# A change to a kernel

A Trainium2 kernel in raw Bass. Each change is traced through the code before it is run; then its result is given, and at the end why.

## The inputs

From the reference program:

~~~python
D_MODEL = 1024
BATCH = 1
SEQ = 256
DEPTH = 2
N_MIXERS = 2
N_META = 16
D_FF = 2816
CONV_WIDTH = 3
HEAD_DIM = 64
V_DIM = 2 * HEAD_DIM
N_HEADS = D_MODEL // (2 * HEAD_DIM)
ROT_DIM = HEAD_DIM // 4
ROPE_THETA = 500000.0
Q_BLOCK = 128
FRONT_PAD = Q_BLOCK - N_META
N_CONV_LAYERS = (DEPTH + N_MIXERS - 1) // N_MIXERS
N_ATTN_LAYERS = DEPTH // N_MIXERS
NORM_EPS = 1e-6
SUBLN_EPS = 1e-5
NEG_INF = -1e30
DEPTH_2 = 1
HEAD_DIM_2 = 128
DSA_HEADS = 4
MOBA_HEADS = 4
IDX_HEADS = 8
IDX_DIM = 64
DSA_TOPK_MAX = 256
MOBA_BLOCK = 256
MOBA_TOPK = 3
D_FF_2 = -(-8 * D_MODEL // 768) * 256
ROPE_THETA_2 = 10000.0
EPS = 1e-6
NEG = -1e30
DSA_Q_BLOCK = 128
MOBA_Q_BLOCK = 32
DSA_W = DSA_HEADS * HEAD_DIM_2
MOBA_W = MOBA_HEADS * HEAD_DIM_2
IN_SIZES = (DSA_W, DSA_W, DSA_W, IDX_HEADS * IDX_DIM, IDX_DIM, IDX_HEADS,
            MOBA_W, MOBA_W, MOBA_W, D_MODEL, D_MODEL)
IN_W = sum(IN_SIZES)
N_MOD = 6
_drawn_inputs = setup_inputs
def setup_inputs(seed=0):
    out = dict(first_inputs(seed))
    for name, value in second_inputs(seed + 1).items():
        if name != "x":
            out[name + "_2"] = value
    return out
def setup_inputs(seed=0):
    import zlib
    import numpy as np
    out = dict(_drawn_inputs(seed))
    spreads = {}
    factors = {'attn_subln_g': 4.648,
     'ln_ffn2': 3.121,
     'b_mod_2': 3.16,
     'g_mix_norm_2': 8.0,
     'g_ffn_norm_2': 6.875,
     'g_q_dsa_2': 8.0,
     'g_k_dsa_2': 8.0,
     'g_q_moba_2': 8.0,
     'g_k_moba_2': 8.0}
    for name, (base, spread) in spreads.items():
        noise = np.random.default_rng([zlib.crc32(name.encode()), seed]).standard_normal(out[name].shape)
        drawn = base * np.exp(spread * noise) if base else spread * noise
        out[name] = __import__('jax').numpy.asarray(drawn.astype(out[name].dtype))
    for name, factor in factors.items():
        out[name] = (out[name] * factor).astype(out[name].dtype)
    return out
~~~

## The kernel

This version passes the check below. Parts that the changes do not touch are left out, as marked.

~~~python
import math
from contextlib import ExitStack
import numpy as np
import concourse.bass as bass
from concourse import mybir
F32, F32R, BF16 = mybir.dt.float32, mybir.dt.float32r, mybir.dt.bfloat16
ACT = mybir.ActivationFunctionType
ALU = mybir.AluOpType
AX = mybir.AxisListType
P = 128
D = 1024
KT = D // P
SEQ, META = 256, 16
# ... lines 14 to 16 left out
UNIT = 2048
RING = 4
GROUP = 4
NEG = -1e30
TAKEN = -3e38
# ... lines 22 to 24 left out
TOPK = min(256, SEQ // 4)
IDX_SCALE = (IDX_HEADS ** -0.5) * (64 ** -0.5)
MOD_UNITS = 24
MOD_PARTS = 4
MOD_PER = MOD_UNITS // MOD_PARTS
V_LN = 0
# ... lines 31 to 33 left out
V_GFFN = V_GMIX + 8
V_GQK = V_GFFN + 8
# ... lines 36 to 38 left out
V_ALL = V_LAM + 4
# ... lines 40 to 42 left out
    def __init__(self, plan, name, units, tiles, tokens, k_outer, quad_banks=False, tail=False):
        self.name, self.units, self.tiles, self.T = name, units, tiles, tokens
        self.u0, self.t0 = plan["u"], plan["t"]
# ... lines 46 to 70 left out
    def evicted(self, t):
        return t - self.e_shift
    def bank(self, t):
        return (t - self.t0) % 4 if self.quad else t % 8
def build(nc, w_units, mod_units, x_in, vectors, constants, tables2, out):
    ctx = ExitStack()
    with ctx:
# ... lines 78 to 83 left out
        def stage(name, key, units, tiles, tokens, k_outer, quad=False):
# ... lines 85 to 122 left out
        def at(name, offset, shape, dt=F32):
# ... lines 124 to 134 left out
        KB = 1024
        qkv2 = {n: at(n, i * 4 * KB, [P, 4, SEQ]) for i, n in enumerate(("q_a", "k_a"))}
        v_a = at("v_a", 8 * KB, [P, 2, HEADS2, P])
        qkv2["q_b"] = at("q_b", 16 * KB, [P, 4, SEQ])
        qkv2["k_b"] = at("k_b", 20 * KB, [P, 4, SEQ])
        v_b = at("v_b", 24 * KB, [P, 2, HEADS2, P])
        v2_T = at("v2_T", 12 * KB, [P, 4, SEQ])
        qi = at("qi", 28 * KB, [P, 4, SEQ])
        gates = at("gates", 32 * KB, [P, 16, SEQ])
        work1 = at("work1", 48 * KB, [P, 4, SEQ])
        work2 = at("work2", 52 * KB, [P, 4, SEQ])
        tab = at("tab", 56 * KB, [P, 4, SEQ])
        o2_hi = at("o2_hi", 0, [P, 8, SEQ], F32R)
# ... lines 148 to 168 left out
        ki = norm_part("ki", 0, [P, SEQ])
        wi_T = norm_part("wi_T", KB, [P, SEQ])
        score = norm_part("score", 2 * KB, [P, 2, SEQ])
        pT2 = norm_part("pT2", 2 * KB, [P, 4, P])
        sel = norm_part("sel", 4 * KB, [P, 2, SEQ], BF16)
        vec = sb("vec", [P, V_ALL])
# ... lines 175 to 181 left out
        head_col = sb("head_col", [P, 16])
# ... lines 183 to 185 left out
        wi = sb("wi", [P, 2, 8])
        top8 = sb("top8", [P, 8])
        ones, ident = con[:, C_ONES:C_ONES + P], con[:, C_IDENT:C_IDENT + P]
        rot1, rot2, rot_i = (con[:, c:c + P] for c in (C_ROT1, C_ROT2, C_ROTI))
        cos1, sin1 = con[:, C_COS1:C_COS1 + TOK], con[:, C_SIN1:C_SIN1 + TOK]
        ps = ctx.enter_context(nc.psum_tensor("ps", [P, 8, 512], F32))
# ... lines 192 to 194 left out
        S = {n: sem(n) for n in (
            "hi_ready", "lo_ready", "weights_used", "tile_done", "tile_evicted",
            "x_hi_ready", "x_ready", "act_in_ready", "a_hi_ready", "a_ready", "silu_done",
            "sq_ready", "sq_used", "sumsq_ready", "stats_done", "std_ready", "rstd_columns", "rstd_spread", "rstd_kept", "f_ready",
            "h_ready", "full_ready", "head_columns", "head_spread",
            "silu_c_ready", "mod_used", "mod_psum", "mod_evicted", "setup_done", "lam_in", "lam_sums", "lam_exp",
# ... lines 201 to 207 stand in the diff
                self.n = {}
            def up(self, name, k=1):
                self.n[name] = self.n.get(name, 0) + k
                return self.n[name]
            def now(self, name):
                return self.n.get(name, 0)
        def used_wait(eng, u):
            if u >= RING:
# ... lines 216 to 221 stand in the diff
        @block.sync
        def _(sp):
# ... lines 224 to 231 left out
        def _(gp):
            gp.dma_start(h[:, :, :], x_in).then_inc(inputs_loaded, 16)
            gp.dma_start(vec[:, :], vectors).then_inc(inputs_loaded, 16)
# ... lines 235 to 242 left out
            gp.wait_ge(S["mod_evicted"], MOD_PARTS)
            gp.dma_start(tab[:, :, :], tables2).then_inc(tables_loaded, 16)
        @block.tensor
        def _(pe):
# ... lines 247 to 259 left out
                pe.wait_ge(S["tile_evicted"], n + shift)
            def group(st, g, xs, i=0, x_base=None, bank_busy=None, between=None):
# ... lines 262 to 379 left out
            def bank7_free():
                for name, n in (("v_stored", c.now("turned")), ("rotation_read", c.now("rotated")),
                                ("head_std", c.now("head_sums")), ("act_in_ready", I0["qkv"] + c.now("head_spread"))):
                    if n:
                        pe.wait_ge(S[name], n)
# ... lines 385 to 387 left out
                pe.wait_ge(S["tile_evicted"], qkv.evicted(qkv.t0 + GROUP * (V_GROUP[g] + 1)))
# ... lines 389 to 394 left out
                pe.wait_ge(S["tile_evicted"], qkv.evicted(qkv.t0 + GROUP * (QK_GROUP[g] + 1)))
# ... lines 396 to 430 left out
            def head_sums(squares, bank):
                for n in range(8):
                    ins = pe.matmul(ps[:, bank, n:n + 1], squares[:, n // 2, (n % 2) * P:(n % 2) * P + P], ones[:, 0:1],
                                    start=True, stop=True)
                ins.then_inc(S["head_sums"], 1)
                c.up("head_sums")
            def head_spread(heads, banks):
                pe.wait_ge(S["head_columns"], c.now("head_sums"))
                for h, bank in zip(heads, (b for b in banks for _ in range(2))):
                    for half in range(2):
                        n = 2 * h + half
                        ins = pe.matmul(ps[:, bank, (n % 4) * P:(n % 4) * P + P],
                                        head_col[:, 8 + n:9 + n].broadcast_to([P, P]), ident, start=True, stop=True)
                ins.then_inc(S["head_spread"], 1)
                c.up("head_spread")
# ... lines 446 to 509 left out
            w_in = stages["w_in"]
# ... lines 511 to 513 left out
            def small_group():
                u = w_in.u0
                pe.wait_ge(S["lo_ready"], u + 1)
                for k in range(KT):
                    pe.wait_ge(S["x_ready"], X0["w_in"] + k + 1)
                    for m in range(2):
                        if k == 0:
                            wait_bank(w_in, w_in.t0 + m)
                        ins = three_pass(ps[:, m, 0:SEQ], u % RING, (k * 2 + m) * P, x_hi[:, k, 0:SEQ],
# ... lines 523 to 558 stand in the diff
                    pe.matmul(ps[:, 4 + comp, 0:n], q[:, head, P * qt:P * qt + P], k[:, head, 0:n],
                              start=True, stop=False)
# ... lines 561 to 644 stand in the diff
            stats(SEQ, side_bank(stages["up", 4]))
# ... lines 646 to 648 left out
        def _(dve):
            c = Count()
            nxt = [0]
            def chain(ins):
                ins.then_inc(S["vec_chain"], 1)
                dve.wait_ge(S["vec_chain"], c.up("vec_chain"))
# ... lines 655 to 658 left out
            def split_to(u_end):
                while nxt[0] < min(u_end, n_units):
                    low_part(nxt[0])
                    nxt[0] += 1
            def low_half(half):
                u, cols = nxt[0], slice(half * UNIT // 2, (half + 1) * UNIT // 2)
                if half == 0:
                    dve.wait_ge(S["hi_ready"], u + 1)
                ins = dve.tensor_tensor(w_lo[:, u % RING, cols], raw[:, u % RING, cols],
                                        w_hi[:, u % RING, cols].bitcast(F32), ALU.subtract)
                if half == 1:
                    ins.then_inc(S["lo_ready"], 1)
                    nxt[0] += 1
            def bcast(row, T, n=2):
                return row[:, 0:T].unsqueeze(1).broadcast_to([P, n, T])
# ... lines 674 to 682 left out
                    dve.tensor_tensor(gate, ps[:, b:b + 2, 0:T], bcast(rstd, T), ALU.mult).then_inc(S["tile_evicted"], 2)
                else:
                    dve.tensor_copy(gate, ps[:, b:b + 2, 0:T]).then_inc(S["tile_evicted"], 2)
                dve.wait_ge(S["tile_done"], t + 4 + 8 * i)
                if n < 4:
                    dve.tensor_tensor(up, ps[:, b + 2:b + 4, 0:T], bcast(rstd, T), ALU.mult).then_inc(S["tile_evicted"], 2)
                else:
                    dve.tensor_copy(up, ps[:, b + 2:b + 4, 0:T]).then_inc(S["tile_evicted"], 2)
                dve.wait_ge(S["tile_evicted"], st.evicted(t + 4) + 8 * i)
# ... lines 692 to 880 left out
                                          ALU.mult).then_inc(S["tile_evicted"], 2)
                    dve.wait_ge(S["tile_evicted"], conv.evicted(t + 4))
# ... lines 883 to 904 left out
                                          ALU.mult).then_inc(S["tile_evicted"], 2)
                        dve.wait_ge(S["tile_evicted"], conv.evicted(t + 2 + 2 * q))
# ... lines 907 to 927 left out
            def evict4(st, g, dst, T, scaled):
                t = st.t0 + GROUP * g + (4 if st.name == "w_in" else 0)
                dve.wait_ge(S["tile_done"], t + 4)
                if scaled:
                    ins = dve.tensor_tensor(dst, ps[:, 0:4, 0:T], bcast(rstd, T, 4), ALU.mult)
                else:
                    ins = dve.tensor_copy(dst, ps[:, 0:4, 0:T])
                ins.then_inc(S["tile_evicted"], 4)
                dve.wait_ge(S["tile_evicted"], st.evicted(t + 4))
            def maxima(n, scale):
                s = c.now("scored")
                c.up("scored")
                col = small[:, s % 4, :]
                dve.wait_ge(S["scored"], s + 1)
                chain(dve.tensor_reduce(col[:, 0:2], ps[:, 4:6, 0:n], AX.X, ALU.max))
                dve.tensor_scalar(col[:, 2:4], col[:, 0:2], -scale, None, ALU.mult).then_inc(S["max_ready"], 1)
            def factors():
                s = c.now("weights_ready")
                c.up("weights_ready")
                col = small[:, s % 4, :]
                dve.wait_ge(S["probs_ready"], 2 * s + 2)
                chain(dve.reciprocal(col[:, 6:8], col[:, 4:6]))
                return col
            def soften(n, scale):
                maxima(n, scale)
                return factors()
# ... lines 954 to 968 left out
                dve.tensor_tensor(turned, ps[:, 7, 0:TOK], sin1, ALU.mult).then_inc(S["rotation_read"], 1)
                dve.tensor_tensor(x, x, cos1, ALU.mult).then_inc(S["vec_chain"], 1)
# ... lines 971 to 973 left out
            def head_roots():
                dve.wait_ge(S["head_std"], c.up("head_std"))
                dve.reciprocal(head_col[:, 8:16], head_col[:, 0:8]).then_inc(S["head_columns"], 1)
# ... lines 977 to 1074 left out
            mod_work = mod_part(3)
            gate_up(3, mod_work)
# ... lines 1077 to 1191 stand in the diff
                dve.tensor_tensor(o2_lo[:, heads, :], f[:, heads, 0:SEQ], o2_hi[:, heads, :].bitcast(F32),
                                  ALU.subtract).then_inc(S["a_ready"], 4)
            dsa, moba, w_out = stages["br_dsa"], stages["br_moba"], stages["w_out"]
            split_to(end_of(dsa) + 3)
            dve.wait_ge(S["gate_ready"], 4)
            for m in range(0, 8, 2):
                t = dsa.t0 + m
                dve.wait_ge(S["tile_done"], t + 2)
                dve.tensor_tensor(gates[:, m:m + 2, :], ps[:, t % 8:t % 8 + 2, 0:SEQ], gates[:, m:m + 2, :],
                                  ALU.mult).then_inc(S["tile_evicted"], 2)
            split_to(end_of(moba) + 3)
            for m in range(0, 8, 2):
# ... lines 1204 to 1208 left out
                dve.tensor_tensor(x, ps[:, t % 8:t % 8 + 2, 0:SEQ], gates[:, 8 + m:10 + m, :],
                                  ALU.mult).then_inc(S["tile_evicted"], 2)
                dve.wait_ge(S["tile_evicted"], moba.evicted(t + 2))
                dve.tensor_tensor(x, x, gates[:, m:m + 2, :], ALU.add).then_inc(S["act_in_ready"], 1)
                dve.wait_ge(S["a_hi_ready"], e + 1)
# ... lines 1214 to 1225 left out
        def _(act):
# ... lines 1227 to 1234 left out
            def split_to(u_end):
                while nxt[0] < min(u_end, n_units):
                    high_part(nxt[0])
                    nxt[0] += 1
# ... lines 1239 to 1241 left out
                act.wait_ge(S["tile_evicted"], st.evicted(t + 2) + 8 * i)
# ... lines 1243 to 1262 left out
            def square(m, src, T):
                if m >= 2:
                    act.wait_ge(S["sq_used"], c.now("sq_used") + max(1, m - 2))
                act.activation(sq[:, m % 2, 0:T], src, ACT.Square).then_inc(S["sq_ready"], 1)
            def root(T, bank):
                act.wait_ge(S["stats_done"], c.up("stats_done"))
                n = 2 if T == 2 * P else 3
                act.activation(std_col[:, 0:n], ps[:, bank, 0:n], ACT.Sqrt, bias=eps[:, 0:1], scale=1.0 / D)\
                   .then_inc(S["std_ready"], 1)
# ... lines 1272 to 1278 stand in the diff
                    act.wait_ge(S["tile_done"], st.t0 + m + 1)
                    if normed:
                        square(m, sums, T)
                    act.activation(f[:, m, 0:T], sums, ACT.Copy).then_inc(S["f_ready"], 1)
# ... lines 1283 to 1288 stand in the diff
                    if update:
                        act.wait_ge(S["h_ready"], c.up("h_ready"))
# ... lines 1291 to 1295 left out
                if full:
                    root(T, bank)
                    for m in range(8):
                        act.wait_ge(S["full_ready"], c.up("full_ready"))
                        act.activation(x_hi[:, m, 0:T], f[:, m, 0:T], ACT.Copy).then_inc(S["x_hi_ready"], 1)
# ... lines 1301 to 1303 left out
            def ln(layer, which):
                at_col = V_LN + 8 * (6 * layer + which)
# ... lines 1306 to 1309 left out
            act.activation(silu_c[:, :], vec[:, V_C:V_C + 8], ACT.Silu).then_inc(S["silu_c_ready"], 1)
# ... lines 1311 to 1326 left out
            up1, up2, qkv, up3, w_in = (stages["up", 1], stages["up", 2], stages["qkv"], stages["up", 3], stages["w_in"])
# ... lines 1328 to 1335 left out
            def soften(n, scale):
                s = c.now("scored")
                c.up("scored")
                col = small[:, s % 4, :]
                act.wait_ge(S["max_ready"], s + 1)
                if s:
                    act.wait_ge(S["weights_ready"], s)
                for comp in range(2):
                    act.activation(pair_a[:, comp, 0:n], ps[:, 4 + comp, 0:n], ACT.Exp, bias=col[:, 2 + comp:3 + comp],
                                   scale=scale, accum_out=col[:, 4 + comp:5 + comp]).then_inc(S["probs_ready"], 1)
# ... lines 1346 to 1374 left out
            def split():
                split_to(nxt[0] + 1)
# ... lines 1377 to 1440 left out
            subln_hi(3)
            tail(stages["attn_out"], up3, ln(1, 4), bank=side_bank(up3))
# ... lines 1443 to 1506 stand in the diff
                   .then_inc(S["gate_ready"], 1)
            dsa, moba = stages["br_dsa"], stages["br_moba"]
            split_to(end_of(dsa) + 3)
            split_to(end_of(moba) + 3)
            for m in range(0, 8, 2):
                x = (pair_a, pair_b)[m // 2 % 2][:, :, 0:SEQ]
                act.wait_ge(S["act_in_ready"], I0["br"] + m // 2 + 1)
                act.activation(z_hi[:, m:m + 2, :], x, ACT.Copy).then_inc(S["a_hi_ready"], 1)
# ... lines 1515 to 1523 left out
def _constants():
# ... lines 1525 to 1538 left out
    def table(tokens, dim, theta, block):
# ... lines 1540 to 1542 left out
        cos, sin = np.ones((P, tokens), f32), np.zeros((P, tokens), f32)
# ... lines 1544 to 1552 left out
def _layout(a):
    def grouped(w):
        k, m = w.shape
        return w.reshape(k // 512, 4, P, m // 512, 512).transpose(3, 0, 2, 1, 4).reshape(-1, P, UNIT)
# ... lines 1557 to 1561 left out
        return grouped(pairs(w, [s for g in range(FT // 2) for s in (256 * g, FF + 256 * g)]))
    units = []
    for i in range(2):
# ... lines 1565 to 1570 left out
        else:
            w = a["attn_w_qkv"][0]
            v = 2 * D
            units += [grouped(pairs(w, [0, D, v, v + 256, 256, D + 256, 512, D + 512, v + 512, v + 768, 768, D + 768])),
                      k_outer(a["attn_w_o"][0])]
        units += [gate_up(a["ffn2_w_gu"][i]), k_outer(a["ffn2_w_down"][i])]
    w = a["w_in_2"][0]
# ... lines 1578 to 1584 stand in the diff
    x = np.concatenate([a["meta_tokens"], a["x"][0]], axis=0).reshape(TOK, KT, P).transpose(2, 1, 0)
    def columns(v):
        return v.reshape(-1, P).T
    cols = []
# ... lines 1589 to 1596 left out
    return np.concatenate(units, axis=0), mod_units, x, np.concatenate(cols, axis=1)
# ... lines 1598 to 1611 left out
~~~

## The check

Each version is built for the chip and then run in the instruction-level simulator with its race detector on. The run must end, and the outputs must be finite and agree with the reference within bounds. A version can fail by a data race, a semaphore race, a deadlock, NaN or inf, wrong values, a read of memory that it has not written, or a refusal by the build. The simulator fills memory that was never written with NaN and refuses most reads of bytes that still belong to an earlier tile. The race detector takes semaphore waits and drains, with what follows from them, as order. Queue order serves between TensorE's matmuls and transposes, except in the row-tile case below; on another engine it does not order a compute instruction's write after an earlier compute instruction's read, whatever the distance. It also counts as data races, when nothing orders them, two engines on one PSUM bank and 32-partition quadrant, reads included; two matmuls from different row tiles of one tiling mode into one bank and quadrant; and two Pool instructions in which different Q7 cores both read or both write the same 16 partitions, the cores being counted from each operand's start partition. A wait on an engine's compute instruction covers its earlier compute instructions. Most reads of SBUF or PSUM bytes last written under another tensor's name are refused, padding included.

## Change 1, to the kernel above

~~~diff
--- before.py
+++ after.py
@@ -201,7 +201,7 @@
             "turned", "v_stored", "rotated", "rotation_read", "normed_heads", "roped", "qk_ready",
             "head_sq", "head_sums", "head_std",
             "scored", "max_ready", "probs_ready", "weights_ready", "p_turned", "pT_ready", "pv_done", "o_evicted",
-            "idx_scored", "idx_relu", "idx_used", "w_turned", "wi_ready", "sel_ready", "gate_ready",
+            "idx_scored", "idx_relu", "idx_used", "sel_ready", "gate_ready",
             "vec_chain")}
         class Count:
             def __init__(self):
@@ -216,6 +216,7 @@
                 name, n = used_by[u - RING]
                 eng.wait_ge(S[name], n)
         QK_GROUP, V_GROUP = (0, 2, 3, 5), (1, 4)
+        V_GROUP2 = (1, 4)
         def end_of(st):
             return st.u0 + st.units
         block = ctx.enter_context(nc.Block())
@@ -523,36 +524,65 @@
                                          x_lo[:, k, 0:SEQ], k == 0, k == KT - 1)
                         if k == KT - 1:
                             ins.then_inc(S["tile_done"], 2)
-            def rotate(matrix, src, tiles, bank):
-                if tiles == 1:
-                    ins = pe.matmul(ps[:, bank, 0:SEQ], matrix, src[:, :], start=True, stop=True)
-                else:
-                    for m in range(2):
-                        ins = pe.matmul(ps[:, bank + m, :], matrix, src[:, 2 * m:2 * m + 2, :], start=True, stop=True)
+            def bank7_free():
+                for name, n in (("v_stored", c.now("turned")), ("rotation_read", c.now("rotated")),
+                                ("head_std", c.now("head_sums")), ("normed_heads", c.now("head_spread") - 4),
+                                ("o_evicted", c.now("pv_done"))):
+                    if n:
+                        pe.wait_ge(S[name], n)
+            def key_and_weights():
+                pe.wait_ge(S["mod_evicted"], 4)
+                bank7_free()
+                pe.wait_ge(S["tile_evicted"], w_in.evicted(w_in.t0 + GROUP))
+                pe.matmul(ps[:, 7, 0:SEQ], rot_i, ki[:, :], start=True, stop=True)
+                for qt in range(2):
+                    ins = pe.transpose(ps[:, 7, SEQ + qt * P:SEQ + (qt + 1) * P], wi_T[:, qt * P:(qt + 1) * P], ident)
                 ins.then_inc(S["rotated"], 1)
-                c.up("roped")
-            def idx_scores(qt, batch):
+                c.up("rotated")
+            def rotate(matrix, src, r):
+                bank7_free()
+                pe.matmul(ps[:, 7, :], matrix, src[:, 2 * r:2 * r + 2, :], start=True, stop=True).then_inc(S["rotated"], 1)
+                c.up("rotated")
+            def rotate_qi(r):
+                pe.wait_ge(S["tile_evicted"], w_in.evicted(w_in.t0 + GROUP * 2))
+                rotate(rot_i, qi, r)
+            def idx_scores(r):
+                qt, heads = ((0, range(8)), (1, range(4)), (1, range(4, 8)))[r]
                 n = P * (qt + 1)
-                if c.now("idx_scored"):
-                    pe.wait_ge(S["idx_relu"], c.now("idx_scored"))
-                for b in range(4):
-                    i = 4 * batch + b
+                pe.wait_ge(S["roped"], 3)
+                if r:
+                    pe.wait_ge(S["idx_relu"], r)
+                for b, i in enumerate(heads):
                     rows = slice(64 * (i % 2), 64 * (i % 2) + 64)
-                    ins = pe.matmul(ps[:, 4 + b, 0:n], qi[rows, i // 2, P * qt:P * qt + P], ki[rows, 0:n],
-                                    start=True, stop=True)
+                    col = b * n
+                    ins = pe.matmul(ps[:, 4 + col // 512, col % 512:col % 512 + n],
+                                    qi[rows, i // 2, P * qt:P * qt + P], ki[rows, 0:n], start=True, stop=True)
                 ins.then_inc(S["idx_scored"], 1)
-                c.up("idx_scored")
-            def turn_v2(g):
-                pe.wait_ge(S["tile_evicted"], w_in.evicted(w_in.t0 + GROUP * (g + 2)))
-                for kt in range(2):
-                    for m in range(4):
-                        ins = pe.transpose(ps[:, 4 + kt, m * P:(m + 1) * P], v2_T[:, m, kt * P:(kt + 1) * P], ident)
+            def turn_v(g, kt):
+                bank7_free()
+                pe.wait_ge(S["tile_evicted"], w_in.evicted(w_in.t0 + GROUP * (V_GROUP2[g] + 2)))
+                for m in range(4):
+                    ins = pe.transpose(ps[:, 7, m * P:(m + 1) * P], v2_T[:, m, kt * P:(kt + 1) * P], ident)
                 ins.then_inc(S["turned"], 1)
                 c.up("turned")
-            def attend2(which, pair, qt):
-                q, k, v = (qkv2["q_a"], qkv2["k_a"], v_a) if which == 0 else (qkv2["q_b"], qkv2["k_b"], v_b)
+            def qk_sums():
+                bank7_free()
+                pe.wait_ge(S["head_sq"], c.up("head_sq"))
+                head_sums(f[:, 4:8, :], 7)
+            def qk_spread(r):
+                bank7_free()
+                head_spread((2 * r, 2 * r + 1), (7,))
+            def qk_rotate(name, r):
+                pe.wait_ge(S["normed_heads"], c.now("head_spread") - 4 - 1 + r)
+                rotate(rot2, qkv2[name], r)
+            def scores2(s):
+                which, pair, qt = s // 4, s // 2 % 2, s % 2
+                q, k = (qkv2["q_a"], qkv2["k_a"]) if which == 0 else (qkv2["q_b"], qkv2["k_b"])
                 n = P * (qt + 1)
                 bias = sel[:, qt, 0:n] if which == 0 else mask[:, META + P - P * qt:META + P - P * qt + n]
+                pe.wait_ge(S["roped"], 7 if which == 0 else 11)
+                pe.wait_ge(S["sel_ready"], 2)
+                pe.wait_ge(S["idx_relu"], 3)
                 pe.wait_ge(S["probs_ready"], 2 * c.now("scored"))
                 for comp in range(2):
                     head = 2 * pair + comp
@@ -561,84 +591,60 @@
                     ins = pe.matmul(ps[:, 4 + comp, 0:n], ident_b[:, :], bias, start=False, stop=True)
                 ins.then_inc(S["scored"], 1)
                 c.up("scored")
+            def turn_p2(s):
+                n = s % 2 + 1
                 pe.wait_ge(S["weights_ready"], c.up("weights_ready"))
                 pe.wait_ge(S["pT_ready"], c.now("p_turned"))
                 for comp in range(2):
-                    for kt in range(qt + 1):
-                        col = (comp * (qt + 1) + kt) * P
+                    for kt in range(n):
+                        col = (comp * n + kt) * P
                         ins = pe.transpose(ps[:, 6, col:col + P], pair_b[:, comp, kt * P:(kt + 1) * P], ident)
                 ins.then_inc(S["p_turned"], 1)
                 c.up("p_turned")
-                pe.wait_ge(S["pT_ready"], c.now("p_turned"))
-                if qt == 0:
-                    pe.wait_ge(S["o_evicted"], c.now("pv_done"))
+            def values2(s):
+                which, pair, n = s // 4, s // 2 % 2, s % 2 + 1
+                v = (v_a, v_b)[which]
+                bank7_free()
+                pe.wait_ge(S["v_stored"], 6 + 2 * which + n)
+                pe.wait_ge(S["pT_ready"], 16 + s + 1)
                 for comp in range(2):
-                    for kt in range(qt + 1):
-                        ins = pe.matmul(ps[:, 7, comp * SEQ + P * qt:comp * SEQ + P * qt + P],
-                                        v[:, kt, 2 * pair + comp, :], pT2[:, comp * (qt + 1) + kt, :],
-                                        start=kt == 0, stop=kt == qt)
-                if qt == 1:
-                    ins.then_inc(S["pv_done"], 1)
-                    c.up("pv_done")
-            def side_free():
-                for name, n in (("roped", c.now("roped")),
-                                ("v_stored", c.now("turned")), ("idx_relu", c.now("idx_scored")),
-                                ("probs_ready", 2 * c.now("scored")), ("pT_ready", c.now("p_turned")),
-                                ("o_evicted", c.now("pv_done"))):
-                    pe.wait_ge(S[name], n)
-            def qk2_job(name):
-                side_free()
-                pe.wait_ge(S["head_sq"], c.up("head_sq"))
-                head_sums(work1, 4)
-                head_spread(range(4), (5, 6))
-                pe.wait_ge(S["normed_heads"], c.up("normed_heads"))
-                rotate(rot2, qkv2[name], 4, 6)
+                    for kt in range(n):
+                        ins = pe.matmul(ps[:, 7, comp * P:comp * P + P], v[:, kt, 2 * pair + comp, :],
+                                        pT2[:, comp * n + kt, :], start=kt == 0, stop=kt == n - 1)
+                ins.then_inc(S["pv_done"], 1)
+                c.up("pv_done")
+            def qk_jobs(name):
+                return {1: [lambda: qk_sums()], 3: [lambda: qk_spread(0)], 4: [lambda: qk_spread(1)],
+                        5: [lambda: qk_rotate(name, 0)], 6: [lambda: qk_rotate(name, 1)]}
             small_group()
-            group(w_in, 0, xs)
-            pe.wait_ge(S["mod_evicted"], 4)
-            pe.wait_ge(S["tile_evicted"], w_in.evicted(w_in.t0 + GROUP))
-            rotate(rot_i, ki, 1, 4)
-            for qt in range(2):
-                ins = pe.transpose(ps[:, 5, qt * P:(qt + 1) * P], wi_T[:, qt * P:(qt + 1) * P], ident)
-            ins.then_inc(S["w_turned"], 1)
-            group(w_in, 1, xs)
-            pe.wait_ge(S["tile_evicted"], w_in.evicted(w_in.t0 + 2 * GROUP))
-            rotate(rot_i, qi, 4, 6)
-            side_free()
-            pe.wait_ge(S["wi_ready"], 1)
-            for qt in range(2):
-                for batch in range(2):
-                    idx_scores(qt, batch)
-            group(w_in, 2, xs)
-            qk2_job("q_a")
-            group(w_in, 3, xs)
-            qk2_job("k_a")
-            group(w_in, 4, xs)
-            side_free()
-            turn_v2(3)
-            group(w_in, 5, xs)
-            qk2_job("q_b")
-            side_free()
-            pe.wait_ge(S["sel_ready"], 2)
-            attend2(0, 0, 0)
-            attend2(0, 0, 1)
-            group(w_in, 6, xs)
-            qk2_job("k_b")
-            side_free()
-            attend2(0, 1, 0)
-            attend2(0, 1, 1)
-            group(w_in, 7, xs)
-            side_free()
-            turn_v2(6)
-            group(w_in, 8, xs)
-            side_free()
-            attend2(1, 0, 0)
-            attend2(1, 0, 1)
-            group(w_in, 9, xs)
-            attend2(1, 1, 0)
-            attend2(1, 1, 1)
+            group(w_in, 0, xs, between={1: [lambda: key_and_weights()]})
+            group(w_in, 1, xs, between={
+                0: [lambda: rotate_qi(0)], 1: [lambda: rotate_qi(1)],
+                3: [lambda: idx_scores(0)], 6: [lambda: idx_scores(1)]})
+            group(w_in, 2, xs, between={
+                0: [lambda: turn_v(0, 0)], 1: [lambda: turn_v(0, 1)], 2: [lambda: idx_scores(2)]})
+            group(w_in, 3, xs, between=qk_jobs("q_a"))
+            group(w_in, 4, xs, between=qk_jobs("k_a"))
+            group(w_in, 5, xs, between={
+                0: [lambda: turn_v(1, 0)], 1: [lambda: turn_v(1, 1)],
+                2: [lambda: scores2(0)],
+                4: [lambda: scores2(1), lambda: turn_p2(0)], 5: [lambda: values2(0)],
+                6: [lambda: scores2(2), lambda: turn_p2(1)], 7: [lambda: values2(1)]})
+            group(w_in, 6, xs, between={
+                0: [lambda: scores2(3), lambda: turn_p2(2)],
+                1: [lambda: values2(2), lambda: qk_sums()],
+                2: [lambda: turn_p2(3)],
+                3: [lambda: values2(3), lambda: qk_spread(0)], 4: [lambda: qk_spread(1)],
+                5: [lambda: qk_rotate("q_b", 0)], 6: [lambda: qk_rotate("q_b", 1)]})
+            group(w_in, 7, xs, between=qk_jobs("k_b"))
+            group(w_in, 8, xs, between={
+                0: [lambda: scores2(4)],
+                2: [lambda: scores2(5), lambda: turn_p2(4)], 3: [lambda: values2(4)],
+                4: [lambda: scores2(6), lambda: turn_p2(5)], 5: [lambda: values2(5)],
+                6: [lambda: scores2(7), lambda: turn_p2(6)], 7: [lambda: values2(6)]})
+            group(w_in, 9, xs, between={1: [lambda: turn_p2(7)], 2: [lambda: values2(7)]})
             group(w_in, 10, xs)
-            side_free()
+            bank7_free()
             k_outer(stages["br_dsa"], (o2_hi, o2_lo), A0["w_in"])
             k_outer(stages["br_moba"], (o2_hi[:, 4:8, :], o2_lo[:, 4:8, :]), A0["w_in"] + 4)
             k_outer(stages["w_out"], (z_hi, z_lo), A0["br"])
@@ -1077,115 +1083,158 @@
             down(3, mod_work)
             w_in = stages["w_in"]
             tail(stages["down", 3], g_out[:, 24:32], w_in, gain2[:, 0:8], shift=mod[:, 0:8], part=3)
-            def rope2(x, which, tiles, bank):
+            def rotation(dst, which, x, r=None):
                 cos, sin = tab[:, 2 * which, :], tab[:, 2 * which + 1, :]
                 dve.wait_ge(S["rotated"], c.up("rotated"))
-                if c.now("roped"):
-                    dve.wait_ge(S["roped"], c.now("roped"))
+                if r is None:
+                    swapped = ps[:, 7, 0:SEQ]
+                else:
+                    x, dst = x[:, 2 * r:2 * r + 2, :], dst[:, 2 * r:2 * r + 2, :]
+                    cos, sin = bcast(cos, SEQ), bcast(sin, SEQ)
+                    swapped = ps[:, 7, :].rearrange("p (a n) -> p a n", a=2)
+                ins = dve.tensor_tensor(dst, swapped, sin, ALU.mult)
+                if r is None:
+                    for qt in range(2):
+                        ins = dve.tensor_scalar(wi[:, qt, :], ps[:, 7, SEQ + qt * P:SEQ + qt * P + 8], IDX_SCALE,
+                                                None, ALU.mult)
+                ins.then_inc(S["rotation_read"], 1)
+                dve.tensor_tensor(x, x, cos, ALU.mult).then_inc(S["vec_chain"], 1)
+                dve.wait_ge(S["rotation_read"], c.up("rotation_read"))
+                dve.wait_ge(S["vec_chain"], c.up("vec_chain"))
+                dve.tensor_tensor(x, x, dst, ALU.add).then_inc(S["roped"], 1)
                 c.up("roped")
-                if tiles == 1:
-                    dve.tensor_tensor(work1[:, 0, :], ps[:, bank, 0:SEQ], sin, ALU.mult)
-                    chain(dve.tensor_tensor(x, x, cos, ALU.mult))
-                    ins = dve.tensor_tensor(x, x, work1[:, 0, :], ALU.add)
-                else:
-                    for m in range(2):
-                        dve.tensor_tensor(work1[:, 2 * m:2 * m + 2, :], ps[:, bank + m, :].rearrange("p (a n) -> p a n", a=2),
-                                          bcast(sin, SEQ, 2), ALU.mult)
-                    chain(dve.tensor_tensor(x, x, bcast(cos, SEQ, 4), ALU.mult))
-                    ins = dve.tensor_tensor(x, x, work1[:, :, :], ALU.add)
-                ins.then_inc(S["roped"], 1)
-            def qk2_job(n, name):
-                x = qkv2[name][:, :, :]
-                head_roots()
-                dve.wait_ge(S["head_spread"], c.up("head_spread"))
-                flat = x.rearrange("p (b a) n -> p b (a n)", b=2)
-                dve.scalar_tensor_tensor(flat, flat, vec[:, V_GQK + n:V_GQK + n + 1], ps[:, 5:7, :], ALU.mult, ALU.mult)\
-                   .then_inc(S["normed_heads"], 1)
-                rope2(x, 0, 4, 6)
-            def idx_scores(qt, batch):
+            def idx_add(r):
+                qt, heads = ((0, range(8)), (1, range(4)), (1, range(4, 8)))[r]
                 n = P * (qt + 1)
-                e = c.up("idx_relu")
-                dve.wait_ge(S["idx_relu"], e)
-                src = (work1, work2)[(e - 1) % 2]
-                for b in range(4):
-                    i = 4 * batch + b
+                dve.wait_ge(S["idx_relu"], r + 1)
+                src = (work1, work2)[r % 2][:, :, :].rearrange("p a n -> p (a n)")
+                for b, i in enumerate(heads):
                     before = mask[:, META + P - P * qt:META + P - P * qt + n] if i == 0 else score[:, qt, 0:n]
-                    ins = dve.scalar_tensor_tensor(score[:, qt, 0:n], src[:, b, 0:n], wi[:, qt, i:i + 1], before,
+                    ins = dve.scalar_tensor_tensor(score[:, qt, 0:n], src[:, b * n:(b + 1) * n], wi[:, qt, i:i + 1], before,
                                                    ALU.mult, ALU.add)
-                    if b < 3:
+                    if i < heads[-1]:
                         chain(ins)
                 ins.then_inc(S["idx_used"], 1)
-                dve.wait_ge(S["idx_used"], e)
+                dve.wait_ge(S["idx_used"], r + 1)
+            def take_best(qt, times):
+                x = score[:, qt, 0:P * (qt + 1)]
+                for _ in range(times):
+                    chain(dve.max(top8[:, :], x))
+                    chain(dve.match_replace(x, top8[:, :], x, TAKEN))
             def select(qt):
                 n = P * (qt + 1)
                 x = score[:, qt, 0:n]
-                for _ in range(TOPK // 8):
-                    chain(dve.max(top8[:, :], x))
-                    chain(dve.match_replace(x, top8[:, :], x, TAKEN))
                 chain(dve.tensor_scalar(x, x, TAKEN / 2, NEG, ALU.is_gt, ALU.mult))
                 dve.tensor_tensor(sel[:, qt, 0:n], x, mask[:, META + P - P * qt:META + P - P * qt + n],
                                   ALU.add).then_inc(S["sel_ready"], 1)
-            def attend2(which, pair, qt):
-                n = P * (qt + 1)
-                col = soften(n, P ** -0.5)
+            def qk_norm(n, name, r):
+                x = qkv2[name][:, 2 * r:2 * r + 2, :].rearrange("p a n -> p (a n)")
+                dve.wait_ge(S["head_spread"], c.up("head_spread"))
+                dve.scalar_tensor_tensor(x, x, vec[:, V_GQK + n:V_GQK + n + 1], ps[:, 7, :], ALU.mult, ALU.mult)\
+                   .then_inc(S["normed_heads"], 1)
+                dve.wait_ge(S["normed_heads"], c.up("normed_heads"))
+            def peak2(s):
+                maxima(P * (s % 2 + 1), P ** -0.5)
+            def normalise(s):
+                n = P * (s % 2 + 1)
+                col = factors()
                 dve.wait_ge(S["p_turned"], c.now("p_turned"))
                 for comp in range(2):
                     ins = dve.tensor_scalar(pair_b[:, comp, 0:n], pair_a[:, comp, 0:n], col[:, 6 + comp:7 + comp],
                                             None, ALU.mult)
                 ins.then_inc(S["weights_ready"], 1)
                 c.up("p_turned")
-                if qt == 1:
-                    dve.wait_ge(S["pv_done"], 16 + c.up("pv_done"))
-                    head = 4 * which + 2 * pair
-                    dve.tensor_copy(f[:, head:head + 2, 0:SEQ], ps[:, 7, :].rearrange("p (a n) -> p a n", a=2))\
-                       .then_inc(S["o_evicted"], 1)
+            def store(g, dst):
+                evict4(w_in, g, dst[:, :, :], SEQ, False)
+            def qk_jobs(n, name):
+                low_half(0)
+                low_half(1)
+                head_roots()
+                qk_norm(n, name, 0)
+                qk_norm(n, name, 1)
+                rotation(work1, 0, qkv2[name], 0)
+                low_half(0)
+                rotation(work1, 0, qkv2[name], 1)
+                low_half(1)
             u0 = w_in.u0
-            split_to(u0 + 5)
+            split_to(u0 + 4)
             dve.wait_ge(S["tile_done"], w_in.t0 + 4)
             dve.tensor_copy(ki[:, :], ps[:, 0, 0:SEQ])
             dve.tensor_copy(wi_T[:, :], ps[:, 1, 0:SEQ]).then_inc(S["tile_evicted"], 4)
             dve.wait_ge(S["tile_evicted"], w_in.evicted(w_in.t0 + 4))
-            dests = [qi, qkv2["q_a"], qkv2["k_a"], v2_T, qkv2["q_b"], qkv2["k_b"], v2_T]
+            split_to(u0 + 5)
             dve.wait_ge(tables_loaded, 16)
-            for g in range(11):
-                split_to(u0 + 2 * g + 6)
-                if g < 7:
-                    if g == 6:
-                        dve.wait_ge(S["turned"], 7)
-                    evict4(w_in, g, dests[g][:, :, :], SEQ, False)
-                else:
-                    k = 4 * (g - 7)
-                    evict4(w_in, g, gates[:, k:k + 4, :], SEQ, False)
-                split_to(u0 + 2 * g + 7)
-                if g == 0:
-                    rope2(ki[:, :], 1, 1, 4)
-                    dve.wait_ge(S["w_turned"], 1)
-                    for qt in range(2):
-                        ins = dve.tensor_scalar(wi[:, qt, :], ps[:, 5, qt * P:qt * P + 8], IDX_SCALE, None, ALU.mult)
-                    ins.then_inc(S["wi_ready"], 1)
-                    dve.wait_ge(S["wi_ready"], 1)
-                elif g == 1:
-                    rope2(qi[:, :, :], 1, 4, 6)
-                    for qt in range(2):
-                        for batch in range(2):
-                            idx_scores(qt, batch)
-                elif g == 2:
-                    qk2_job(0, "q_a")
-                    select(0)
-                elif g == 3:
-                    qk2_job(1, "k_a")
-                    select(1)
-                elif g == 5:
-                    qk2_job(2, "q_b")
-                    attend2(0, 0, 0)
-                    attend2(0, 0, 1)
-                elif g == 6:
-                    qk2_job(3, "k_b")
-                    attend2(0, 1, 0)
-                    attend2(0, 1, 1)
-                elif g in (8, 9):
-                    attend2(1, g - 8, 0)
-                    attend2(1, g - 8, 1)
+            rotation(work1[:, 0, :], 1, ki[:, :])
+            split_to(u0 + 6)
+            store(0, qi)
+            rotation(work1, 1, qi, 0)
+            low_half(0)
+            rotation(work1, 1, qi, 1)
+            low_half(1)
+            idx_add(0)
+            low_half(0)
+            low_half(1)
+            store(1, v2_T)
+            idx_add(1)
+            low_half(0)
+            low_half(1)
+            idx_add(2)
+            take_best(0, 4)
+            low_half(0)
+            low_half(1)
+            take_best(0, TOPK // 8 - 4)
+            select(0)
+            store(2, qkv2["q_a"])
+            qk_jobs(0, "q_a")
+            take_best(1, 4)
+            store(3, qkv2["k_a"])
+            qk_jobs(1, "k_a")
+            take_best(1, TOPK // 8 - 4)
+            select(1)
+            dve.wait_ge(S["turned"], 8)
+            store(4, v2_T)
+            low_half(0)
+            low_half(1)
+            peak2(0)
+            normalise(0)
+            peak2(1)
+            low_half(0)
+            normalise(1)
+            peak2(2)
+            low_half(1)
+            store(5, qkv2["q_b"])
+            normalise(2)
+            peak2(3)
+            low_half(0)
+            normalise(3)
+            head_roots()
+            low_half(1)
+            qk_norm(2, "q_b", 0)
+            qk_norm(2, "q_b", 1)
+            rotation(work1, 0, qkv2["q_b"], 0)
+            low_half(0)
+            rotation(work1, 0, qkv2["q_b"], 1)
+            low_half(1)
+            store(6, qkv2["k_b"])
+            qk_jobs(3, "k_b")
+            store(7, gates[:, 0:4, :])
+            low_half(0)
+            peak2(4)
+            normalise(4)
+            peak2(5)
+            low_half(1)
+            normalise(5)
+            peak2(6)
+            low_half(0)
+            normalise(6)
+            peak2(7)
+            low_half(1)
+            store(8, gates[:, 4:8, :])
+            normalise(7)
+            split_to(u0 + 24)
+            store(9, gates[:, 8:12, :])
+            split_to(u0 + 26)
+            store(10, gates[:, 12:16, :])
             for which in range(2):
                 heads = slice(4 * which, 4 * which + 4)
                 dve.wait_ge(S["a_hi_ready"], E0["w_in"] + which + 1)
@@ -1272,7 +1321,7 @@
             def tail(st, nx, next_gain, full=False, normed=True, bank=None):
                 T = st.T
                 off = TOK - T
-                split_to(nx.u0 + 3)
+                split_to(nx.u0 + 2)
                 act.activation(eps[:, 2:3], eps[:, 0:1], ACT.Sqrt)
                 for m in range(8):
                     sums = ps[:, st.bank(st.t0 + m), 0:T]
@@ -1283,6 +1332,7 @@
                 if normed:
                     c.up("sq_used", 6)
                     root(T, bank)
+                split_to(nx.u0 + 3)
                 prepare(T, off, next_gain, full, bank)
             def prepare(T, off, next_gain, full, bank, update=True):
                 for m in range(8):
@@ -1443,64 +1493,100 @@
             before_evictions(up3, side_bank(up3))
             gate_up(3)
             tail(stages["down", 3], w_in, None, full=True, bank=7)
-            def qk2_job(n, name):
-                act.wait_ge(S["tile_evicted"], w_in.evicted(w_in.t0 + GROUP * ((1, 2, 4, 5)[n] + 2)))
-                act.wait_ge(S["roped"], c.now("roped"))
-                act.activation(work1[:, :, :], qkv2[name][:, :, :], ACT.Square).then_inc(S["head_sq"], 1)
+            def qk_squares(group, name):
+                act.wait_ge(S["tile_evicted"], w_in.evicted(w_in.t0 + GROUP * (group + 2)))
+                act.activation(f[:, 4:8, 0:SEQ], qkv2[name][:, :, :], ACT.Square).then_inc(S["head_sq"], 1)
+            def qk_std(n):
                 act.wait_ge(S["head_sums"], 2 + n + 1)
-                act.activation(head_col[:, 0:8], ps[:, 4, 0:8], ACT.Sqrt,
+                act.wait_ge(S["head_columns"], 2 + n)
+                act.activation(head_col[:, 0:8], ps[:, 7, 0:8], ACT.Sqrt,
                                bias=eps[:, 0:1], scale=1.0 / P).then_inc(S["head_std"], 1)
-                c.up("roped")
-            def store_v2(n, dst):
+            def relu(r):
+                act.wait_ge(S["idx_scored"], r + 1)
+                if r == 2:
+                    act.wait_ge(S["idx_used"], 1)
+                dst = (work1, work2)[r % 2][:, :, :].rearrange("p (b a) n -> p b (a n)", b=2)
+                act.activation(dst, ps[:, 4:6, :], ACT.Relu).then_inc(S["idx_relu"], 1)
+            def store_v2(n):
                 act.wait_ge(S["turned"], 6 + n + 1)
-                act.activation(dst[:, :, :, :], ps[:, 4:6, :].rearrange("p k (a n) -> p k a n", a=4), ACT.Copy)\
-                   .then_inc(S["v_stored"], 1)
-            def attend2(qt):
-                n = P * (qt + 1)
-                soften(n, P ** -0.5)
+                act.activation((v_a, v_b)[n // 2][:, n % 2, :, :], ps[:, 7, :].rearrange("p (a n) -> p a n", a=4),
+                               ACT.Copy).then_inc(S["v_stored"], 1)
+            def exps2(s):
+                soften(P * (s % 2 + 1), P ** -0.5)
+            def store_p2(s):
+                w = 2 * (s % 2 + 1)
                 act.wait_ge(S["p_turned"], c.up("p_turned"))
-                act.activation(pT2[:, 0:2 * (qt + 1), :], ps[:, 6, 0:2 * n].rearrange("p (w n) -> p w n", n=P),
-                               ACT.Copy).then_inc(S["pT_ready"], 1)
-            u0 = w_in.u0
-            c.n["roped"] = 2
-            split_to(u0 + 5)
-            for g in range(11):
-                split_to(u0 + 2 * g + 7)
-                if g == 1:
-                    act.wait_ge(S["roped"], 2)
-                    for qt in range(2):
-                        for _ in range(2):
-                            e = c.up("idx_scored")
-                            n = P * (qt + 1)
-                            act.wait_ge(S["idx_scored"], e)
-                            if e > 2:
-                                act.wait_ge(S["idx_used"], e - 2)
-                            act.activation((work1, work2)[(e - 1) % 2][:, :, 0:n], ps[:, 4:8, 0:n], ACT.Relu)\
-                               .then_inc(S["idx_relu"], 1)
-                elif g == 2:
-                    act.wait_ge(S["idx_used"], 4)
-                    qk2_job(0, "q_a")
-                elif g == 3:
-                    qk2_job(1, "k_a")
-                elif g == 4:
-                    store_v2(0, v_a)
-                elif g == 5:
-                    qk2_job(2, "q_b")
-                    attend2(0)
-                    attend2(1)
-                elif g == 6:
-                    qk2_job(3, "k_b")
-                    attend2(0)
-                    attend2(1)
-                elif g == 7:
-                    store_v2(1, v_b)
-                elif g in (8, 9):
-                    attend2(0)
-                    attend2(1)
+                act.activation(pT2[:, 0:w, :], ps[:, 6, 0:w * P].rearrange("p (w n) -> p w n", w=w), ACT.Copy)\
+                   .then_inc(S["pT_ready"], 1)
+            def store_o2(s):
+                head = 4 * (s // 4) + 2 * (s // 2 % 2)
+                cols = slice(P * (s % 2), P * (s % 2) + P)
+                act.wait_ge(S["pv_done"], 16 + s + 1)
+                act.activation(f[:, head:head + 2, cols], ps[:, 7, 0:2 * P].rearrange("p (a n) -> p a n", a=2), ACT.Copy)\
+                   .then_inc(S["o_evicted"], 1)
+            def branch_hi(which):
+                heads = slice(4 * which, 4 * which + 4)
+                act.wait_ge(S["o_evicted"], 16 + 4 * which + 4)
+                act.activation(o2_hi[:, heads, :], f[:, heads, 0:SEQ], ACT.Copy).then_inc(S["a_hi_ready"], 1)
+            split_to(w_in.u0 + 6)
+            split()
+            relu(0)
+            split()
+            relu(1)
+            split()
+            store_v2(0)
+            store_v2(1)
+            relu(2)
+            split()
+            for n, (group, name) in enumerate(((2, "q_a"), (3, "k_a"))):
+                split()
+                qk_squares(group, name)
+                qk_std(n)
+                split()
+            split()
+            store_v2(2)
+            store_v2(3)
+            exps2(0)
+            split()
+            store_p2(0)
+            exps2(1)
+            store_o2(0)
+            store_p2(1)
+            exps2(2)
+            store_o2(1)
+            split()
+            qk_squares(5, "q_b")
+            store_p2(2)
+            exps2(3)
+            store_o2(2)
+            qk_std(2)
+            store_p2(3)
+            store_o2(3)
+            split()
+            split()
+            qk_squares(6, "k_b")
+            qk_std(3)
+            split()
+            split()
+            exps2(4)
+            store_p2(4)
+            exps2(5)
+            store_o2(4)
+            split()
+            store_p2(5)
+            exps2(6)
+            store_o2(5)
+            store_p2(6)
+            exps2(7)
+            store_o2(6)
+            split()
+            store_p2(7)
+            store_o2(7)
             for which in range(2):
-                heads = slice(4 * which, 4 * which + 4)
-                act.wait_ge(S["o_evicted"], 16 + 2 * which + 2)
-                act.activation(o2_hi[:, heads, :], f[:, heads, 0:SEQ], ACT.Copy).then_inc(S["a_hi_ready"], 1)
+                branch_hi(which)
+            split()
+            split()
+            split()
             for k in range(4):
                 act.wait_ge(S["tile_evicted"], w_in.evicted(w_in.t0 + GROUP * (k + 9)))
                 act.activation(gates[:, 4 * k:4 * k + 4, :], gates[:, 4 * k:4 * k + 4, :], ACT.Sigmoid)\
@@ -1578,7 +1664,8 @@
     key = w[:, 2048:2112]
     small = np.concatenate([key, key, w[:, 2112:2120], np.zeros((D, 120), np.float32)], axis=1)
     units.append(small.reshape(KT, P, 256).transpose(1, 0, 2).reshape(1, P, UNIT))
-    units.append(grouped(np.concatenate([w[:, 1536:2048], w[:, 0:1536], w[:, 2120:]], axis=1)))
+    starts = (1536, 1024, 0, 512, 3144, 2120, 2632, 3656, 4168, 4680, 5192)
+    units.append(grouped(np.concatenate([w[:, s:s + 512] for s in starts], axis=1)))
     units += [k_outer(a["w_br_dsa_2"][0]), k_outer(a["w_br_moba_2"][0]), k_outer(a["w_out_2"][0]),
               gate_up(a["w_gate_up_2"][0]), k_outer(a["w_down_2"][0])]
     mod_units = a["w_mod_2"][0].reshape(P, 8, MOD_UNITS, 256).transpose(2, 0, 1, 3)
~~~

### Trace

1. Hunks in order.
   - Semaphores: `w_turned` and `wi_ready` go.
   - `V_GROUP2 = (1, 4)` is new.
   - PE: side work moves into `between` slots. Bank 7 takes key, rotations, V turns, head sums, spreads and PV. Banks 4-5 take index scores and scores, bank 6 the P turns. `bank7_free` is redefined.
   - DVE: `rotation`, `idx_add`, `take_best`, `qk_norm`, `peak2`, `normalise`, a new store order, and work1/work2/score.
   - ACT tail: `split_to(nx.u0 + 2)`, then `+ 3` after `root`.
   - ACT w_in part: squares now go into f[:, 4:8], Relu reads banks 4-5, `store_v2` works per half, `store_o2` is on ACT, and `split()` calls are spread out.
   - Layout: `starts` reorders the eleven 512-column groups.

2. Layout. Column offsets are DSA q 0, k 512, v 1024, qi 1536, key 2048, wi 2112, MoBA q 2120, k 2632, v 3144, gates 3656. `starts` gives qi, v_a, q_a, k_a, v_b, q_b, k_b and four gate groups. The DVE stores are qi, v2_T, q_a, k_a, v2_T, q_b, k_b, gates. These match, and `V_GROUP2` names groups 1 and 4.

3. Key and weights. PE waits for `w_in.t0 + GROUP` evicted, then writes bank 7 columns 0-255 (rot_i times ki) and 256-511 (two transposes). All of these use the full 128 rows. `rotation(..., r=None)` reads both pieces on DVE, the second into `wi`. `rotation_read` sits on the last `wi` write and is waited on, so `idx_add` reads a finished `wi`. The removed `w_turned` and `wi_ready` are replaced by `rotated` and `rotation_read`.

4. Does work1 get overwritten while the ki add reads it? The qi rotation on DVE follows `rotated`. PE issues that only after `tile_evicted` for group 0, an increment on the DVE instruction behind the ki add. A wait on an engine's compute instruction covers its earlier compute instructions, so the order holds. The r=1 half uses work1[:, 2:4].

5. Index scores, PE, r=0: qt 0, heads 0-7, n=128.
   - b=0, i=0: rows 0-63, col 0, bank 4 columns 0-127.
   - b=1, i=1: rows 64-127, col 128, bank 4 columns 128-255.
   - b=2: rows 0-63, bank 4 columns 256-383.
   - b=3: rows 64-127, bank 4 columns 384-511.
   - b=4 to 7: the same alternation in bank 5.
   - r=1 and r=2, n=256: b=0 and b=1 share bank 4, b=2 and b=3 share bank 5, with rows alternating again.
   Coverage is complete: 1024 columns in every case, which the Relu of `ps[:, 4:6, :]` reads in full.

6. Which row tiles are these? `rows = slice(64 * (i % 2), ...)` starts the operands at partition 0 or 64 with K=64. The Trainium skill's TensorE page takes the row tile from where lhsT and rhs start in SBUF. Heads 0 and 1 are therefore different row tiles of one 64-row mode. The output is 128 partitions, so all four quadrants of bank 4 are written by both.

7. Is anything between them? The loop holds only `pe.matmul(ps[:, 4 + col // 512, ...])`. `idx_scored` is incremented once after the last, and the waits on `roped` and `idx_relu` stand before the loop. The Trainium skill's PSUM page says different row tiles cannot access one PSUM bank at the same time and that software must synchronise them; disjoint columns do not help. It reports error 1004 or wrong sums for such pairs. Queue order does not serve across row tiles of one tiling mode. The removed code used `ps[:, 4 + b, 0:n]`, one bank per head for four heads, and waited on `idx_relu` before reusing the banks. That separation is gone. This is a race on the first call, certain on every schedule.

8. Do other matmuls share the fault? `scores2` contracts all 128 rows of q and k, comp 0 in bank 4 and comp 1 in bank 5. `head_sums`, the spreads and the transposes also use full rows. Of the printed matmuls, only the index scores split rows.

9. Head work: `head_spread` starts from 4, as `normed_heads` subtracts 4. After two spreads the count is 6, so `qk_rotate` waits for 1 with r=0 and 2 with r=1, matching the two `qk_norm` increments. Bank 7 between spreads is closed by `bank7_free` on `normed_heads`. head_col[0:8] is guarded by ACT's `head_columns` wait, 2 + n.

10. f as squares buffer: are squares overwritten early? ACT writes the next squares only after `qk_std`, which waited for `head_sums`. `store_o2(4)` is the first output into f[:, 4:8] and follows `qk_std(3)`. Outputs 0-3 use f[:, 0:4].

11. Aliases: pT2 shares bytes with score. `store_p2(0)` needs `p_turned`, hence `weights_ready` from `normalise(0)`, after `select(1)`. ACT writes it before `values2` reads it. o2_hi over q_a and k_a is written after `store_o2(7)`, which waited for the last PV. v2_T is refilled after `turned` reaches 8: 6 earlier plus two.

12. Softmax pipeline: `scores2(1)` waits for `probs_ready` of step 0. `turn_p2(0)` needs `normalise(0)`, which DVE issues before `peak2(1)`. ACT's `store_p2(0)`, `exps2(1)`, `store_o2(0)` match PE's turn 0, scores 1 (already issued), values 0. No cycle appears there.

13. Weight splits: ACT reaches unit u0+5 first, and DVE reaches units 4 and 5 before `store(0)`. PE's group 0 needs units 1 and 2 and group 1 units 3 and 4, so the index scores are reached. The helper `high_part` and the body of `group` are left out, so exact ring waits stay open.

14. Weighing: the counts, aliases and pipeline order checked hold on the printed lines. The index scores place row tiles 0 and 64 in bank 4, all quadrants, back to back with no wait. This is met in group 1, before any softmax work, on every schedule. The forecast is a data race on PSUM bank 4 between the matmuls of heads 0 and 1.

Verdict before the run: it fails with a data race (chance of passing: 4 in 100).

### Result

The version failed with a data race.

~~~text
PsumBankConflict: PSUM bank conflict (core 0): PE WRITE(ps) and the earlier PE WRITE(ps) both use PSUM bank 4, partitions 0-31, and nothing orders them: the earlier instruction is PE instruction #8405 and engine PE is only synchronized with PE instructions through #8380. PSUM collision: two Tensor Engine matmuls from different row tiles (stationary operands at SBUF partitions 0 and 64, tiling mode 64x128) write the same PSUM bank quadrant (partitions 0-127 and 0-127) without ordering. The PE array runs different row tiles of one tiling mode concurrently; on trn2 this is NRT error 1004 (PSUM_COLLISION) at 4 or more fp32 columns per matmul and silently wrong sums at 1-2 columns.
Prior Instruction I-6963 :  PE Matmult wait:S[roped]>=3 out=[dt.float32@ps_set+2048:[[4096, 128], [1, 128]]] in=[dt.float32@ki_79_set:[[256, 64], [1, 128]], dt.float32@qi_65_set:[[1024, 64], [1, 128]]] start_tensor_calc=True stop_tensor_calc=True tile_size=(64, 128) tile_position=(0, 0) 
Current Instruction I-6964 :  PE Matmult out=[dt.float32@ps_set+2176:[[4096, 128], [1, 128]]] in=[dt.float32@ki_79_set+16384:[[256, 64], [1, 128]], dt.float32@qi_65_set+65536:[[1024, 64], [1, 128]]] start_tensor_calc=True stop_tensor_calc=True tile_size=(64, 128) tile_position=(64, 0) 
~~~

## Trying a fix

Steps 6 and 7 found it. I-6963 (ki and qi at partition 0) and I-6964 (partition 64) are heads 0 and 1 of `idx_scores(0)`, both in bank 4 at `ps` offsets 2048 and 2176. Each row half needs its own bank, and `idx_add` must read that layout.

~~~diff
--- before.py
+++ after.py
@@ -555,5 +555,5 @@
                 for b, i in enumerate(heads):
                     rows = slice(64 * (i % 2), 64 * (i % 2) + 64)
-                    col = b * n
+                    col = b % 2 * 512 + b // 2 * n
                     ins = pe.matmul(ps[:, 4 + col // 512, col % 512:col % 512 + n],
                                     qi[rows, i // 2, P * qt:P * qt + P], ki[rows, 0:n], start=True, stop=True)
@@ -1111,5 +1111,6 @@
                 for b, i in enumerate(heads):
                     before = mask[:, META + P - P * qt:META + P - P * qt + n] if i == 0 else score[:, qt, 0:n]
-                    ins = dve.scalar_tensor_tensor(score[:, qt, 0:n], src[:, b * n:(b + 1) * n], wi[:, qt, i:i + 1], before,
+                    col = b % 2 * 512 + b // 2 * n
+                    ins = dve.scalar_tensor_tensor(score[:, qt, 0:n], src[:, col:col + n], wi[:, qt, i:i + 1], before,
                                                    ALU.mult, ALU.add)
                     if i < heads[-1]:
~~~

Even heads now fill bank 4 and odd heads bank 5, so each bank has one row tile per call, and `idx_relu` parts the calls. Four 128-column or two 256-column blocks still fill 512 columns, and the flattened Relu output keeps the same offsets for `idx_add`. No semaphore count moves. The remaining risk is a later fault in the softmax pipeline, the ring waits or the left-out lines of `group`, which the first race hid. Chance of passing: 83 in 100.

The patched version passed the check.

The pass confirms that one row tile per bank clears the reported conflict and that `idx_add` reads the matching columns; the patched version was not run on a chip. The patch cures the fault: it adds no wait and keeps banks 4 and 5 for the scores. Separate banks were not the only cure: a semaphore wait that orders the matmuls of the two row tiles would also meet the rule. Both edits ran together, so neither is proven alone. No other printed matmul splits its rows this way.

## Why change 1 failed

The deciding rule is in the Trainium skill's PSUM page: matmuls from different row tiles of one tiling mode may not write one bank and quadrant unordered, even at disjoint columns. Before the change, `ps[:, 4 + b, 0:n]` gave each of the four heads of a batch its own bank, and the wait on `idx_relu` stood before those banks were reused. A chip would be harmed too: at 128 columns the page gives error 1004.

The trace in hindsight. Steps 5 to 7 decided it, and they hold: the column arithmetic, the row tiles at partitions 0 and 64, and the missing wait between matmuls. Recounted: r=0 fills 8 x 128 and r=1 and r=2 each fill 4 x 256, 1024 columns every time; after two spreads the `normed_heads` waits are 6 - 4 - 1 = 1 and then 2. Step 13 left the ring waits open because `group` and `high_part` are left out. The patched version keeps the later pipeline unchanged, so its pass supports steps 9 to 13 in the simulator only.

To carry over. When a change packs several matmuls into one PSUM bank, work out each one's start partition in SBUF: if they come from different row tiles of one tiling mode and their outputs share a quadrant, disjoint columns and queue order do not make the bank safe, so give each row tile its own bank or order the matmuls with a semaphore wait or an explicit drain.
